# A change to a kernel

A Trainium2 kernel in raw Bass. Each change is traced through the code before it is run; then its result is given, and at the end why.

## The inputs

From the reference program:

~~~python
D_MODEL = 1024
BATCH = 1
SEQ = 256
DEPTH = 2
MEM_LEN = 256
N_EVEN = (DEPTH + 1) // 2
N_ODD = DEPTH // 2
MIX_WIDTH = D_MODEL
A_WIDTH = MIX_WIDTH // 2
A_CONV = 3
B_WIDTH = MIX_WIDTH - A_WIDTH
POOL_WINDOWS = (2, 4, 8, 16)
B_GROUP = B_WIDTH // len(POOL_WINDOWS)
IN_COLS = 3 * A_WIDTH + B_WIDTH
C_CONV = 31
XATTN_HEADS = 4
XATTN_HEAD_DIM = D_MODEL // XATTN_HEADS
D_FF = ((8 * D_MODEL // 3 + 255) // 256) * 256
N_EXPERTS = 8
TOP_K = 2
D_FF_EXPERT = 7 * D_MODEL // 2
EPS = 1e-6
DEPTH_2 = 1
CHUNK = 64
Q_BLOCK = 128
MEM_HEADS = 4
MEM_DIM = D_MODEL // MEM_HEADS
FOX_DIM = 64
FOX_W = D_MODEL // 4
FOX_HEADS = FOX_W // FOX_DIM
DIFF_QK_DIM = 32
DIFF_V_DIM = 2 * DIFF_QK_DIM
DIFF_W = D_MODEL // 4
DIFF_HEADS = DIFF_W // DIFF_V_DIM
HGRN_DIM = 128
HGRN_W = D_MODEL - FOX_W - DIFF_W
HGRN_HEADS = HGRN_W // HGRN_DIM
MIX_W = FOX_W + DIFF_W + HGRN_W
IN_SIZES = (FOX_W, FOX_W, FOX_W, FOX_HEADS, DIFF_W, DIFF_W, DIFF_W, HGRN_W, HGRN_W, HGRN_W, HGRN_W)
def setup_inputs(seed=0):
    out = dict(first_inputs(seed))
    for name, value in second_inputs(seed + 1).items():
        if name != "x":
            out[name + "_2"] = value
    return out
def setup_inputs(seed=0):
    import zlib
    import numpy as np
    out = dict(_drawn_inputs(seed))
    spreads = {}
    factors = {'xa_norm': 5.349,
     'lam_q2_2': 4.048,
     'lam_k2_2': 6.62,
     'diff_norm_g_2': 10.045,
     'hgrn_norm_g_2': 8.0,
     'fox_fb_2': 3.204,
     'lam_q1_2': 5.918,
     'lam_k1_2': 2.672}
    for name, (base, spread) in spreads.items():
        noise = np.random.default_rng([zlib.crc32(name.encode()), seed]).standard_normal(out[name].shape)
        drawn = base * np.exp(spread * noise) if base else spread * noise
        out[name] = jnp.asarray(drawn.astype(out[name].dtype))
    for name, factor in factors.items():
        out[name] = (out[name] * factor).astype(out[name].dtype)
    return out
~~~

## The kernel

This version passes the check below. Parts that the changes do not touch are left out, as marked.

~~~python
from contextlib import ExitStack
import numpy as np
import concourse.bass as bass
from concourse import mybir
F32 = mybir.dt.float32
F32R = mybir.dt.float32r
I32 = mybir.dt.int32
ALU = mybir.AluOpType
ACT = mybir.ActivationFunctionType
X = mybir.AxisListType.X
P = 128
T = 256
HALVES = T // P
D = 1024
KC = D // P
PANEL = 512
HALF = KC * PANEL // 2
SLOTS = 3
SPLITS = 3
# ... lines 20 to 25 left out
TAPS_ON_PE = 2
# ... lines 27 to 79 left out
def _unit(name, weight, c0, n, columns, src, layer=0):
# ... lines 81 to 83 left out
    src = "memory" if tag == "B" else "x"
# ... lines 85 to 121 left out
MOES = {
# ... lines 123 to 145 left out
def program(nc, ins, const_in, out):
    ctx = ExitStack()
    with ctx:
# ... lines 149 to 151 left out
        def S(name):
            if name not in sems:
                sems[name] = ctx.enter_context(nc.semaphore(name))
            return sems[name]
        ring = sb("ring", [P, 7, HALF])
        w_high = sb("w_high", [P, SPLITS, HALF], F32R)
        w_low = sb("w_low", [P, SPLITS, HALF], F32R)
        parts = sb("parts", [P, 3 * KC * P], F32R)
        x_high, x_low = (parts[:, i * D:(i + 1) * D].rearrange("p (k t) -> p k t", t=P) for i in range(2))
        h_high, h_low = (parts[:, 2 * D + i * 512:2 * D + (i + 1) * 512].rearrange("p (k t) -> p k t", t=P) for i in range(2))
        const = sb("const", [P, RESIDENT])
        H = sb("H", [P, HALVES, D])
        XS = sb("XS", [P, HALVES, D])
# ... lines 165 to 172 left out
        ps = ctx.enter_context(nc.psum_tensor("ps", [P, 8, 512], F32))
# ... lines 174 to 178 left out
        def w_(off, *shape):
            n = int(np.prod(shape))
            v = work[:, off:off + n]
            if len(shape) == 2:
                return v.rearrange("p (a b) -> p a b", b=shape[1])
            if len(shape) == 3:
                return v.rearrange("p (a b c) -> p a b c", b=shape[1], c=shape[2])
            return v
# ... lines 187 to 195 left out
        def vec(name, r=0):
            a = VEC_AT[name] + r
            return cols[:, a:a + 1]
# ... lines 199 to 206 left out
        ssq, var, std, rstd, rstd16 = sm(2), sm(2), sm(2), sm(2), sm(2)
# ... lines 208 to 228 left out
        RK = gates[:, 72:106].rearrange("p (a e) -> p a e", e=17)
        CBS = gates[:, 106:118].rearrange("p (a e) -> p a e", e=6)
        GS = gates[:, 118:122]
# ... lines 232 to 253 left out
        FACTOR = {"ffn": (w_(1024, T), w_(1280, 2, P)), "gate": (w_(4352, T), w_(4608, 2, P))}
# ... lines 255 to 295 left out
        landed, landed_count = [], {}
# ... lines 297 to 323 left out
        def wait_panel(eng, i):
            s, v = landed[i]
            eng.wait_ge(S(f"landed{s}"), v)
# ... lines 327 to 348 left out
        def moe_sem(k, name):
            return S(f"moe{k}_{name}")
        @block.sync
        def _(sync):
            def load(i, wait):
# ... lines 354 to 356 left out
                for where, src in pieces:
# ... lines 358 to 362 left out
                    sync.dma_start(dst, src).then_inc(S(f"landed{slot(i)}"), 16)
            def experts(k, source):
                c = MOES[k]
                slots, halves = c["slots"], stream(c)
                sync.sem_inc(moe_sem(k, "split"), slots)
                def group(g, turn):
                    for j, (kind, chunk, half) in enumerate(halves):
                        sync.wait_ge(moe_sem(k, "split"), turn * len(halves) + (j + 1))
                        src = source(kind, g, chunk, half)
                        dst = ring[:, j % slots, :].rearrange("p (k n) -> p k n", n=src.shape[2])
                        sync.dma_start(dst, src).then_inc(moe_sem(k, f"landed{j % slots}"), 16)
# ... lines 374 to 376 left out
                turns = sync.value_load(count[0:1, k - 1:k], min_val=c["groups"], max_val=2 * c["groups"])
# ... lines 378 to 382 left out
                if k == 1:
                    sync.wait_ge(moe_sem(k, "split"), turns * len(halves) + slots)
            last = {0: 0, 1: 10, 2: 14, 3: 36, 4: 46}
            n_dense = moe1_panel
            sync.dma_start(H[:, :, :], ins["x"][0].rearrange("(a p) d -> p a d", p=P)).then_inc(S("x_loaded"), 16)
# ... lines 388 to 412 left out
        def _(pool):
# ... lines 414 to 424 left out
            def memory(turns, name):
                pool.wait_ge(S("turned"), 4 * turns)
                pool.dma_start(XS[:, :, :], ins[name][0].rearrange("(a p) d -> p a d", p=P)).then_inc(S("memory_loaded"), 16)
            loads = {0: 0, 1: 0}
            def row(b, src):
                if loads[b]:
                    pool.wait_ge(S(f"brow{b}_used"), loads[b])
                loads[b] += 1
                pool.dma_start(brow[:, b, :], src).then_inc(S(f"brow{b}_loaded"), 16)
            def expert_rows(k, source, ready, value, dst):
                pool.wait_ge(S(ready), value)
                pool.dma_start(row_store[k].rearrange("(a p) d -> p a d", p=P), source[:, :, :]).then_inc(S("rows_stored"), 16)
                if k == 2:
                    pool.wait_ge(S("xs_ready"), 6)
# ... lines 439 to 443 left out
                turns = pool.value_load(count[0:1, k - 1:k], min_val=MOES[k]["groups"], max_val=2 * MOES[k]["groups"])
                with pool.Fori(0, turns) as it:
                    pool.wait_ge(moe_sem(k, "outputs_by_act"), it + 1)
                    pool.sem_inc(S("rows_asked"), 1)
                    pool.indirect_dma_start(sums[k], bass.IndirectOffsetOnAxis(add_at[:, 0:1], 0), expert_out[:, :], None,
                                            compute_op=ALU.add).then_inc(moe_sem(k, "rows_added"), 16)
                    pool.wait_ge(moe_sem(k, "rows_wanted"), it + 1)
                    pool.sem_inc(S("rows_asked"), 1)
                    pool.indirect_dma_start(expert_in[:, :], None, row_store[k], bass.IndirectOffsetOnAxis(rows_at[:, 0:1], 0))\
                        .then_inc(moe_sem(k, "rows_loaded"), 16)
                pool.wait_ge(moe_sem(k, "rows_added"), turns * 16 + 16)
                pool.sem_inc(S("rows_asked"), 1)
# ... lines 456 to 488 left out
            pool.dma_start(out[0].rearrange("(a p) d -> p a d", p=P), H[:, :, :]).then_inc(S("levels_loaded"), 16)
            pool.wait_ge(S("levels_loaded"), 32)
        @block.tensor
        def _(pe):
# ... lines 493 to 763 left out
            memory_projections("B", "xs_ready", 3)
# ... lines 765 to 789 left out
            def route(k, ready, value, src):
# ... lines 791 to 794 left out
                E, G = MOES[k]["experts"], MOES[k]["groups"]
# ... lines 796 to 816 left out
                mm(ps[:, 5, 16:16 + G], ONES, SEL[:, 1, 0:G], start=False, stop=True).then_inc(S("ranks_ready"), 1)
            def experts(k, x):
# ... lines 819 to 834 stand in the diff
                        last = mm(ps[:, 7, 0:FILLED + 1], PR[:, tc, :], CBS[:, tc, :], start=(tc == 0), stop=(tc == 1))
                    last.then_inc(moe_sem(k, "rows_found"), 1)
                def turn_rows(turn):
# ... lines 838 to 840 left out
                    last.then_inc(moe_sem(k, "gathered"), 1)
                def turn_picks():
                    pe.wait_ge(S("last_picked"), k)
                    for tc in range(2):
                        last = nc.tensor.transpose(ps[:, 7, T + tc * P:T + (tc + 1) * P], PR[:, tc, :], IDENT)
# ... lines 846 to 855 left out
                        .then_inc(S("scattered"), 1)
                pe.sem_inc(moe_sem(k, "read"), SPLITS)
# ... lines 858 to 864 stand in the diff
                        for fb in range(4):
                            last = nc.tensor.transpose(ps[:, 4, fb * P:(fb + 1) * P], HID[:, fb, :], IDENT)
                        last.then_inc(moe_sem(k, "hidden_turned"), 1)
                    for j, (kind, ch, half) in enumerate(halves):
                        pe.wait_ge(moe_sem(k, "split"), it * N + (j + 1 + NS))
                        wh, wl = w_high[:, j % SPLITS, :], w_low[:, j % SPLITS, :]
                        if j == N - 4:
                            turn_rows(it + 1)
                        if j == N - 3:
                            turn_hidden(C - 1)
                        if kind == "down":
                            if half == 0:
                                if ch == 0:
                                    pe.wait_ge(moe_sem(k, "outputs_by_act"), it + 1)
                                pe.wait_ge(moe_sem(k, "hidden_split"), it * C + (ch + 1))
# ... lines 880 to 886 left out
                        else:
                            bank = 0 if kind == "gate" else 1
                            if half == 0:
                                pe.wait_ge(moe_sem(k, "silu" if kind == "gate" else "gated"), it * C + (ch + 1))
                            for f in range(4):
                                kc, o = 4 * half + f, f * PANEL
                                last = product(ps[:, bank, :], (x_high[:, kc, :], x_low[:, kc, :]),
                                               (wh[:, o:o + PANEL], wl[:, o:o + PANEL]),
                                               start=(kc == 0), stop=(kc == KC - 1))
                        last.then_inc(moe_sem(k, "read"), 1)
                        for t in range(C - 1):
                            if j == chunk_at(t) + 5:
# ... lines 899 to 904 stand in the diff
                pe.wait_ge(S("added"), 4 * k)
            route(1, None, None, None)
            experts(1, XS)
            turn(H, "h_ready", 1)
# ... lines 909 to 914 left out
            def fox_scores():
                evicted("fqk")
                for tc in range(2):
                    for place, h in enumerate(HEAD_ORDER):
# ... lines 919 to 925 left out
                        else:
                            o = ps[:, 5 + place // 2, place % 2 * T:place % 2 * T + T]
                            mm(o, q, FQK[p0:p0 + 64, 2 + h // 2, :], start=True, stop=False)
# ... lines 929 to 935 stand in the diff
                        p0, keys = 64 * (h % 2) + 32 * which, (tc + 1) * P
                        n, bank = (P, 4 + 3 * (place // 2)) if tc == 0 else (T, 5 + place // 2)
# ... lines 938 to 944 stand in the diff
                for place in range(4):
# ... lines 946 to 998 left out
            project("fqk", first=True)
# ... lines 1000 to 1006 stand in the diff
            turn_map(1)
            project("dqk", halves=(1,))
            attend_map(1, FV)
            turn_keys()
# ... lines 1011 to 1017 stand in the diff
            diff_scores(1)
# ... lines 1019 to 1027 left out
            attend_map(2, DV)
            evicted("hf")
# ... lines 1030 to 1036 stand in the diff
                if lv + 2 < 8:
                    level_spans(lv + 2)
# ... lines 1039 to 1049 left out
            turn(XS, "xs_ready", 5)
# ... lines 1051 to 1053 left out
            attention("C", 2, H, "h_ready", 2)
            route(2, "h_ready", 3, H)
            experts(2, H)
        @block.scalar
        def _(act):
            A = nc.scalar.activation
            n_ = {"sq": 0, "sqrt": 0, "turn": 0, "high": 0, "ln": 0}
# ... lines 1061 to 1073 left out
            def layer_norm(src=H):
# ... lines 1075 to 1082 left out
            def rms(src, ready, n, junk=XS, shared=True):
                squares(src, ready, n, junk, shared)
                root()
            def columns(dst, gain, banks=(4, 5)):
                n_["turn"] += 1
                act.wait_ge(S("turned"), 4 * n_["turn"] - 2)
                for kc in range(4):
                    src = ps[:, 4 + kc // 2, kc % 2 * T:kc % 2 * T + T]
                    if gain is None:
                        last = A(dst[:, kc, :], src, ACT.Copy)
                    else:
                        last = A(dst[:, kc, :], src, ACT.Copy, scale=vec(gain[0], gain[1] + kc))
                    if kc % 2:
                        last.then_inc(S("columns_by_act"), 1)
            def columns_high(gain, half=None):
                if half != 1:
                    n_["turn"] += 1
                for kc in range(KC) if half is None else range(4 * half, 4 * half + 4):
# ... lines 1101 to 1103 left out
                    if gain is None:
                        last = A(XT_high[:, kc, :], src, ACT.Copy)
# ... lines 1106 to 1109 left out
            def highs(end):
                while n_["high"] < end:
                    q = n_["high"]
                    wait_panel(act, pieces_split[q][0])
                    if q >= SPLITS:
                        act.wait_ge(S("parts_read"), q - SPLITS + 1)
                    A(half_tile(q, w_high), half_source(q), ACT.Copy).then_inc(S("parts_high"), 1)
# ... lines 1117 to 1121 left out
            def take_columns(name, dst):
                u = UNIT[name]
                unit_ready(act, u)
                A(dst, PAIRS[u % 2].rearrange("p a (b t) -> p (a b) t", t=T), ACT.Copy).then_inc(S(f"unit_read{u % 2}"), 1)
# ... lines 1126 to 1133 left out
            def map_columns(n):
                act.wait_ge(S("probs_turned"), n)
                A(MAPS_T[n][0], ps[:, 4:6, :].rearrange("p a (b t) -> p (a b) t", t=T), ACT.Copy).then_inc(S("probsT_by_act"), 1)
# ... lines 1137 to 1157 left out
            def attention(tag, a, gain, ready):
                def softmax_pair(p):
                    for tc in range(2):
                        act.wait_ge(S("pair_bias"), 4 * a + 2 * p + tc + 1)
                        for g in range(2):
                            j = 4 * tc + 2 * p + g
                            last = A(PROB[:, tc, 2 * p + g, :], ps[:, 4 + 2 * p + tc, g * T:g * T + T], ACT.Exp, bias=nbias[:, j:j + 1],
                                     scale=(1.0 / 16 if tag == "C" else rstd16[:, tc:tc + 1]), accum_out=den[:, j:j + 1])
# ... lines 1166 to 1200 left out
            A(cols[:, 0:VEC_ROWS], ps[:, 0, 0:VEC_ROWS], ACT.Copy).then_inc(S("cols_ready"), 1)
# ... lines 1202 to 1211 left out
            for g in range(4):
                last = A(w_(10240, KC, T)[:, 4 + g, :], ps[:, 4 + g // 2, g % 2 * T:g % 2 * T + T], ACT.Copy,
                         scale=vec("ev_pool_scale", g))
# ... lines 1215 to 1220 left out
            rms(H, "h_updated", 2)
            act.wait_ge(S("small_loaded"), 16 * 10)
            A(router_parts[1][:, :, 0:8], router1, ACT.Copy)
            A(router_parts[2][:, :, 0:16], router, ACT.Copy).then_inc(S("router_by_act"), 1)
# ... lines 1225 to 1241 left out
            rms(H, "ffn_added", 2, junk=w_(6144, HALVES, D))
            highs(halves_to("value0"))
            for j in range(2):
# ... lines 1245 to 1247 left out
                for b in range(4):
                    last = A(w_(2304, 4, T)[:, b, :], w_(3328, 4, T)[:, b, :], ACT.Sigmoid, bias=vec("od_pw1_b", 8 + 4 * j + b))
# ... lines 1250 to 1255 left out
            for b in range(TAPS_ON_PE):
                for k in range(CONV):
# ... lines 1258 to 1260 left out
                    A(w_(5376, DIAGONALS, P)[:, i % DIAGONALS, :], IDENT, ACT.Copy,
                      scale=vec("od_dw_w", KC * k + KC - TAPS_ON_PE + b)).then_inc(S("diagonal_ready"), 1)
            act.wait_ge(S("diagonal_used"), TAPS_ON_PE * CONV)
            for b in range(TAPS_ON_PE):
                kc = KC - TAPS_ON_PE + b
                last = A(w_(2304, KC, T)[:, kc, :], ps[:, 4 + b, 0:T], ACT.Identity, bias=vec("od_dw_b", kc))
# ... lines 1267 to 1269 left out
            for kc in range(KC):
                A(w_(0, KC, T)[:, kc, :], w_(2304, KC, T)[:, kc, :], ACT.Silu, scale=vec("od_ln_g", kc), bias=vec("od_ln_b", kc))
                last = A(XT_high[:, kc, :], w_(2304, KC, T)[:, kc, :], ACT.Silu, scale=vec("od_ln_g", kc), bias=vec("od_ln_b", kc))
                if kc % 2:
# ... lines 1274 to 1287 stand in the diff
                def outputs(turn):
                    act.wait_ge(moe_sem(k, "read"), turn * N + SPLITS)
                    act.wait_ge(moe_sem(k, "rows_added"), turn * 16 + 16)
                    A(expert_out.rearrange("p (a n) -> p a n", a=2), ps[:, 2:4, :], ACT.Copy).then_inc(moe_sem(k, "outputs_by_act"), 1)
# ... lines 1292 to 1301 stand in the diff
                    def hidden_high(ch):
                        act.wait_ge(moe_sem(k, "hidden_turned"), it * C + (ch + 1))
                        A(h_parts[ch % 2][0], ps[:, 4, :].rearrange("p (k t) -> p k t", t=P), ACT.Copy)\
# ... lines 1305 to 1310 stand in the diff
                                silu(ch)
                            if j == chunk_at(ch) + 8:
                                hidden_high(ch)
# ... lines 1314 to 1322 stand in the diff
                E = MOES[k]["experts"]
                A(LOGIT_ROWS[0:2 * E, :], ps[0:2 * E, 4, 0:T], ACT.Copy).then_inc(S("logit_rows"), 1)
            columns_high(("od_norm_moe", 0), 0)
            columns_high(("od_norm_moe", 0), 1)
            squares(H, "h_updated", 4, XS, True)
            logit_rows(1)
# ... lines 1329 to 1334 stand in the diff
            layer_norm()
            highs(halves_to("fqk", 1))
# ... lines 1337 to 1343 left out
            A(FQK[:, 0:2, :], PAIRS[u % 2][:, 0, :].rearrange("p (b t) -> p b t", t=T), ACT.Copy, scale=0.125)
            A(FQK[:, 2:4, :], PAIRS[u % 2][:, 1, :].rearrange("p (b t) -> p b t", t=T), ACT.Copy).then_inc(S(f"unit_read{u % 2}"), 1)
# ... lines 1346 to 1348 left out
            step(A(ffa, ffa, ACT.Exp, scale=-1.0))
# ... lines 1350 to 1356 left out
            step(A(LF, LF, ACT.Exp, scale=-1.0))
            A(LF, LF, ACT.Ln, bias=1.0).then_inc(S("log1p_ready"), 1)
            A(KR, PAIRS[u % 2], ACT.Sigmoid, scale=-1.0).then_inc(S("recurrent_keys"), 1)
# ... lines 1360 to 1364 left out
            A(KH, ps[:, 4:6, :].rearrange("p a (b t) -> p (a b) t", t=T), ACT.Copy).then_inc(S("keys_columns"), 1)
# ... lines 1366 to 1396 left out
            layer_norm()
            columns_high(None)
# ... lines 1399 to 1404 stand in the diff
        def _(dve):
            V = nc.vector
            step = Steps(dve, S("vector_step"))
            n_ = {"sq": 0, "rt": 0, "xs": 0, "turn": 0, "act": 0, "halves": 0, "ln": 0, "b0": 0, "b1": 0}
            MUL, ADD, SUB = ALU.mult, ALU.add, ALU.subtract
            def rsqrt(dst=None, src=None):
                n_["rt"] += 1
                dve.wait_ge(S("deviation_ready"), n_["rt"])
                step(V.reciprocal(dst if dst is not None else rstd, src if src is not None else std))
            def factor(junk=XS):
                n_["sq"] += 1
                step(V.tensor_tensor_reduce(out=junk[:, 1, :], in0=H[:, 1, :], in1=H[:, 1, :], scale=1.0, scalar=0.0,
# ... lines 1417 to 1419 left out
            def factor_rows(name):
                row, rows = FACTOR[name]
                for tc in range(2):
                    last = V.tensor_scalar(rows[:, tc, :], ONES, rstd[:, tc:tc + 1], None, MUL)
# ... lines 1424 to 1427 left out
            def rms(src, dst, eps, gain=None):
                n_["sq"] += 1
                if src is H:
                    step(V.tensor_tensor_reduce(out=dst[:, 1, :], in0=src[:, 1, :], in1=src[:, 1, :], scale=1.0, scalar=0.0,
# ... lines 1432 to 1435 left out
                g = None if gain is None else row(gain)
                for tc in range(2):
                    if gain is None:
                        last = V.tensor_scalar(dst[:, tc, :], src[:, tc, :], rstd[:, tc:tc + 1], None, MUL)
                    else:
                        last = V.scalar_tensor_tensor(dst[:, tc, :], src[:, tc, :], rstd[:, tc:tc + 1], g, MUL, MUL)
                if gain is not None:
                    use_row(gain, last)
                    dve.sem_inc(S("xs_ready"), 1)
                else:
                    last.then_inc(S("xs_ready"), 1)
            def columns(dst, gain):
# ... lines 1448 to 1450 left out
                for kc in range(4, 8):
# ... lines 1452 to 1454 left out
                    else:
                        last = V.tensor_scalar(dst[:, kc, :], src, vec(gain[0], gain[1] + kc), None, MUL)
                    if kc % 2:
                        last.then_inc(S("columns_by_vector"), 1)
            def columns_low(gain, half=None):
                if half != 1:
                    n_["turn"] += 1
                for kc in range(KC) if half is None else range(4 * half, 4 * half + 4):
# ... lines 1463 to 1465 left out
                    src, high = ps[:, 4 + kc // 2, kc % 2 * T:kc % 2 * T + T], XT_high[:, kc, :].bitcast(F32)
                    if gain is None:
                        last = V.tensor_tensor(XT_low[:, kc, :], src, high, SUB)
                    else:
                        last = V.scalar_tensor_tensor(XT_low[:, kc, :], src, vec(gain[0], gain[1] + kc), high, MUL, SUB)
# ... lines 1471 to 1500 left out
            def use_row(b, last):
                last.then_inc(S(f"brow{b}_used"), 1)
                dve.wait_ge(S(f"brow{b}_used"), n_[f"b{b}"])
            def row(b):
                n_[f"b{b}"] += 1
                dve.wait_ge(S(f"brow{b}_loaded"), 16 * n_[f"b{b}"])
                return brow[:, b, :]
            def layer_norm(signal, src=H):
# ... lines 1509 to 1524 left out
                dve.sem_inc(S(signal), 1)
# ... lines 1526 to 1542 left out
            def map_scores(tc):
# ... lines 1544 to 1546 left out
            def attention(tag, a, gain):
# ... lines 1548 to 1568 left out
                def attended_low(h):
                    dve.wait_ge(S("attended_high"), 4 * a + h + 1)
                    V.tensor_tensor(XT_low[:, 2 * h:2 * h + 2, :], ps[:, 4 + h, :].rearrange("p (b t) -> p b t", t=T),
                                    XT_high[:, 2 * h:2 * h + 2, :].bitcast(F32), SUB).then_inc(S("attended_low"), 1)
# ... lines 1573 to 1651 left out
            dve.sem_inc(S("pooled"), 1)
# ... lines 1653 to 1660 left out
            dve.sem_inc(S("h_updated"), 1)
            attention("A", 0, ("xa_norm", 0))
            dve.sem_inc(S("h_updated"), 1)
# ... lines 1664 to 1681 left out
            def ffn_hidden(f):
# ... lines 1683 to 1688 left out
                V.tensor_tensor(f_parts(FL), F, f_parts(FH).bitcast(F32), SUB).then_inc(S("ffn_hidden_split"), 1)
# ... lines 1690 to 1721 left out
            for j in range(2):
# ... lines 1723 to 1730 left out
                dve.sem_inc(S("gate_scaled"), 1)
# ... lines 1732 to 1739 left out
                for b in range(4):
                    last = V.scalar_tensor_tensor(inner[:, b, :], inner[:, b, :], vec("od_pw1_b", 4 * j + b),
# ... lines 1742 to 1744 left out
                if j == 0:
                    rms(XS, XS, EPS)
                    lows(halves_to("value1"))
            columns(XT, ("xa_norm_mem", 8))
            for k in range(CONV):
                for kc in range(KC - TAPS_ON_PE):
                    wv = vec("od_dw_w", KC * k + kc)
                    if k == 0:
                        last = V.tensor_scalar(CO[:, kc, :], HC[:, kc, 0:T], wv, vec("od_dw_b", kc), MUL, ADD)
# ... lines 1754 to 1756 left out
            dve.sem_inc(S("features_by_vector"), 1)
# ... lines 1758 to 1761 left out
            step(V.tensor_tensor(CO, CO, rep(MEAN), SUB))
# ... lines 1763 to 1767 left out
            for kc in range(KC):
# ... lines 1769 to 1771 left out
                last = V.tensor_tensor(XT_low[:, kc, :], SQ[:, kc, :], XT_high[:, kc, :].bitcast(F32), SUB)
# ... lines 1773 to 1775 left out
            b = row(0)
            use_row(0, V.tensor_tensor(H[:, :, :], H[:, :, :], b.rearrange("p (a n) -> p a n", a=1).broadcast_to([P, 2, D]), ADD))
# ... lines 1778 to 1783 left out
            dve.sem_inc(S("h_updated"), 1)
            attention("B", 1, ("xa_norm", 8))
            dve.sem_inc(S("h_updated"), 1)
            def first_best(values, a, n, best, pick, tmp):
# ... lines 1788 to 1790 left out
                step(V.tensor_tensor(tmp, values, v3(best), ALU.is_equal))
                step(V.tensor_tensor(tmp, tmp, iom, MUL))
                step(V.tensor_reduce(VI[:, 0:a], tmp, X, ALU.min))
                step(V.tensor_tensor(pick, iom, v3(VI[:, 0:a]), ALU.is_equal))
            def remove(values, pick):
                step(V.scalar_tensor_tensor(values, pick, -REMOVED, values, MUL, ADD))
            def ranks(k):
                c = MOES[k]
                G, M = c["groups"], c["members"]
                dve.wait_ge(S("ranks_ready"), k)
                r = ps[:, 5, 0:16].rearrange("p (a e) -> p a e", e=8)[:, :, 0:G]
                step(V.scalar_tensor_tensor(RK[:, :, 0:G], r, 1.0, SEL[:, :, 0:G], ADD, MUL))
                step(V.tensor_scalar(RK[:, :, 0:G], RK[:, :, 0:G], -1.0, None, ADD))
                V.tensor_scalar(RK[:, :, G:2 * G], RK[:, :, 0:G], -float(P), None, ADD)
                V.memset(RK[:, :, 2 * G:2 * G + 1], -1.0)
                V.memset(CB[:, :, 2 * G * M:(2 * G + 1) * M], 0.0)
                V.tensor_copy(CB[:, :, G * M:2 * G * M], CB[:, :, 0:G * M])
# ... lines 1808 to 1813 stand in the diff
                N, NS = len(halves), c["slots"]
                PR, HID, SG = w_(0, 2, P), w_(1536, PANEL), w_(2048, PANEL)
                iota = c_("iota")
                def pick(turn):
                    for tc in range(2):
                        V.tensor_copy(CBS[:, tc, 0:M], CB[:, tc, bass.ds(turn * M, M)])
                        last = V.tensor_scalar(PR[:, tc, :], iota, RK[:, tc, bass.ds(turn, 1)], None, ALU.is_equal)
                    last.then_inc(moe_sem(k, "picked"), 1)
                def pick_last(turn):
# ... lines 1823 to 1830 stand in the diff
                def places():
                    V.tensor_scalar(next_at[:, :], ps[:, 7, FILLED:FILLED + 1], UNFILLED, SPARE, ADD, ALU.min)
# ... lines 1833 to 1844 left out
                def outputs_low():
                    dve.wait_ge(S("last_outputs"), k)
                    V.tensor_tensor(y_low.rearrange("p (a n) -> p a n", a=2), ps[:, 2:4, :],
                                    y_high.bitcast(F32).rearrange("p (a n) -> p a n", a=2), SUB)\
                        .then_inc(S("outputs_by_vector"), 1)
                def add(i):
                    dve.wait_ge(S("scattered"), 4 * (k - 1) + (i + 1))
                    d = dst[:, i // 2, i % 2 * 512:(i % 2 + 1) * 512]
# ... lines 1853 to 1864 stand in the diff
                        m = ch // c["chunks"]
                        V.scalar_tensor_tensor(HID, ps[:, 1, :], GS[:, m:m + 1], SG, MUL, MUL).then_inc(moe_sem(k, "gated"), 1)
                    def hidden_low(ch):
                        dve.wait_ge(moe_sem(k, "hidden_high"), it * C + (ch + 1))
                        V.tensor_tensor(h_parts[ch % 2][1], ps[:, 4, :].rearrange("p (k t) -> p k t", t=P),
                                        h_parts[ch % 2][0].bitcast(F32), SUB).then_inc(moe_sem(k, "hidden_split"), 1)
                    for j in range(N):
                        if j == PICK_AT:
                            pick(it + 1)
                        if j == MOVE_AT:
                            move_places(it)
                        if j == ROWS_AT + 3:
                            rows_wanted(it + 1)
# ... lines 1878 to 1880 left out
                            if j == chunk_at(ch) + 8:
                                hidden_low(ch)
# ... lines 1883 to 1891 stand in the diff
                dve.wait_ge(S("rows_back"), 16 * k)
                for i in range(4):
                    add(i)
                dve.wait_ge(S("added"), 4 * k)
            columns_low(("od_norm_moe", 0), 1)
            factor()
            dve.wait_ge(S("const_loaded"), 16)
            step(V.tensor_scalar(IOM, c_("iota")[:, 0:16], -99.0, None, ADD))
# ... lines 1900 to 1912 left out
            step(V.tensor_tensor(SEL, e8(O0), e8(O1), ADD))
            dve.sem_inc(S("chosen"), 1)
# ... lines 1915 to 1925 stand in the diff
            r3 = lambda t, n: t.rearrange("p (a n) -> p a n", n=1).broadcast_to([P, 2, n])
# ... lines 1927 to 1930 left out
            experts(1, H)
            dve.sem_inc(S("moe_done"), 1)
# ... lines 1933 to 1936 left out
            g = row(1)
            for tc in range(2):
                last = V.scalar_tensor_tensor(H[:, tc, :], H[:, tc, :], rstd[:, tc:tc + 1], g, MUL, MUL)
            use_row(1, last)
# ... lines 1941 to 1949 left out
            step(V.tensor_tensor(nlam, lame[:, 1:2], lame[:, 0:1], SUB))
# ... lines 1951 to 1961 left out
            step(V.tensor_tensor(logf_fox, logf_fox, ffa, SUB))
            V.tensor_scalar(minus_logf, logf_fox, -1.0, None, MUL).then_inc(S("fox_log"), 1)
# ... lines 1964 to 1974 stand in the diff
                step(last)
# ... lines 1976 to 1983 left out
            V.scalar_tensor_tensor(LF, PAIRS[u % 2], 0.0, LF, ALU.min, SUB).then_inc(S(f"unit_read{u % 2}"), 1)
            lows(halves_to("dv"))
            dve.wait_ge(S("small_attended"), 1)
            V.tensor_copy(XS[:, :, 0:256], ps[:, 7, :].rearrange("p (a n) -> p a n", a=2)).then_inc(S("small_read"), 1)
# ... lines 1988 to 1991 left out
            lows(halves_to("hq"))
# ... lines 1993 to 1999 stand in the diff
                                                      mask, MUL, ADD)
                return last
            step(masked_map(0))
            dve.sem_inc(S("diff_map"), 1)
# ... lines 2004 to 2006 left out
            use_row(0, masked_map(1))
            dve.sem_inc(S("diff_map"), 1)
# ... lines 2009 to 2041 left out
            lows(halves_to("hg"))
# ... lines 2043 to 2049 stand in the diff
                V.tensor_scalar(dss, dss, 1.0 / d, LN_EPS, MUL, ADD).then_inc(S("variance_ready"), 1)
            def head_scale(src, d, gain, extra):
# ... lines 2052 to 2061 left out
            for lv in range(8):
# ... lines 2063 to 2065 left out
                if lv == 3:
                    head_variance(h4(OD), h4(XS[:, :, 512:768]), 64)
# ... lines 2068 to 2076 left out
            V.tensor_tensor(OH, OH, HG, MUL).then_inc(S("xs_ready"), 1)
            dve.wait_ge(S("xs_ready"), 5)
# ... lines 2079 to 2092 left out
            V.tensor_scalar(XS[:, :, :], H[:, :, :], ALPHA, None, MUL).then_inc(S("xs_ready"), 1)
# ... lines 2094 to 2104 left out
            dve.sem_inc(S("chosen"), 1)
# ... lines 2106 to 2120 left out
            dve.sem_inc(S("moe_done"), 1)
# ... lines 2122 to 2141 left out
~~~

## The check

Each version is built for the chip and then run in the instruction-level simulator with its race detector on. The run must end, and the outputs must be finite and agree with the reference within bounds. A version can fail by a data race, a semaphore race, a deadlock, NaN or inf, wrong values, a read of memory that it has not written, or a refusal by the build. The simulator fills memory that was never written with NaN and refuses most reads of bytes that still belong to an earlier tile.

## Change 1, to the kernel above

~~~diff
--- before.py
+++ after.py
@@ -819,16 +819,17 @@
                 c = MOES[k]
                 M, NS, C, halves = c["members"], c["slots"], c["members"] * c["chunks"], stream(c)
                 N = len(halves)
-                PR, HID = w_(0, 2, P), w_(1536, 4, P)
+                PR, PR_SCALED, HID = w_(0, 2, P), w_(256, 2, P), w_(1536, 4, P)
                 def gather(turn):
                     pe.wait_ge(moe_sem(k, "picked"), turn + 1)
                     for tc in range(2):
                         mm(ps[:, 7, 0:FILLED + 1], PR[:, tc, :], CBS[:, tc, :], start=(tc == 0), stop=(tc == 1))
                     for kc in range(KC):
                         for tc in range(2):
-                            last = mm(ps[:, 5 + kc // 4, kc % 4 * P:kc % 4 * P + P], x[:, tc, kc * P:(kc + 1) * P],
-                                      PR[:, tc, :], start=(tc == 0), stop=(tc == 1))
-                    last.then_inc(moe_sem(k, "gathered"), 1)
+                            last = mm(ps[:, kc // 2, kc % 2 * P:kc % 2 * P + P], H[:, tc, kc * P:(kc + 1) * P],
+                                      (PR_SCALED if k == 1 else PR)[:, tc, :], start=(tc == 0), stop=(tc == 1))
+                        if kc % 2:
+                            last.then_inc(S("first_gathered"), 1)
                 def find_rows(turn):
                     pe.wait_ge(moe_sem(k, "picked"), turn + 1)
                     for tc in range(2):
@@ -858,7 +859,7 @@
                 gather(0)
                 pe.wait_ge(S("turns_ready"), k)
                 turns = pe.value_load(count[0:1, k - 1:k], min_val=c["groups"], max_val=2 * c["groups"])
-                with pe.Fori(0, turns) as it:
+                def a_turn(it):
                     pe.wait_ge(moe_sem(k, "gathered_split"), it + 1)
                     def turn_hidden(ch):
                         pe.wait_ge(moe_sem(k, "gated"), it * C + (ch + 2))
@@ -899,6 +900,9 @@
                                 turn_hidden(t)
                         if j == ROWS_AT:
                             find_rows(it + 1)
+                a_turn(0)
+                with pe.Fori(1, turns) as it:
+                    a_turn(it)
                 turn_picks()
                 for i in range(4):
                     scatter(i)
@@ -929,7 +933,7 @@
                             mm(o[:, 0:P], first, upto, start=False, stop=False)
                             mm(o[:, P:T], first, ones, start=False, stop=False)
                             last = mm(o[:, P:T], second, upto, start=False, stop=True)
-                    last.then_inc(S("fox_scores"), 1)
+                    last.then_inc(S("map_scores"), 1)
             def diff_scores(which):
                 for tc in range(2):
                     for place, h in enumerate(HEAD_ORDER):
@@ -938,7 +942,7 @@
                         o = ps[:, bank, place % 2 * n:place % 2 * n + n]
                         last = mm(o, DQK[p0:p0 + 32, h // 2, tc * P:(tc + 1) * P], DQK[p0:p0 + 32, 2 + h // 2, 0:keys],
                                   start=True, stop=True)
-                    last.then_inc(S("diff_scores"), 1)
+                    last.then_inc(S("map_scores"), 1)
             def turn_map(n):
                 first, second = MAPS[n]
                 pe.wait_ge(S("probs_ready"), 2 * n)
@@ -1000,7 +1004,7 @@
             project("fv")
             project("hf", halves=(0,))
             fox_sums()
-            pe.wait_ge(S("fox_sums_read"), 1)
+            pe.wait_ge(S("small_read"), 1)
             fox_scores()
             project("hf", halves=(1,))
             project("dqk", halves=(0,))
@@ -1011,7 +1015,7 @@
             project("dv")
             evicted("dqk")
             pe.wait_ge(S("keys_columns"), 1)
-            pe.wait_ge(S("small_read"), 1)
+            pe.wait_ge(S("small_read"), 2)
             diff_scores(0)
             project("hq", halves=(0,))
             pe.wait_ge(S("diff_map"), 1)
@@ -1030,7 +1034,7 @@
             pe.wait_ge(S("levels_loaded"), 16)
             level_spans(0)
             project("hg", halves=(1,))
-            pe.wait_ge(S("small_read"), 2)
+            pe.wait_ge(S("small_read"), 3)
             level_spans(1)
             evicted("hi")
             for lv in range(8):
@@ -1274,14 +1278,28 @@
                     last.then_inc(S("columns_by_act"), 1)
             highs(halves_to("pw2_1"))
             attention("B", 1, ("xa_norm", 8), ("h_updated", 3))
+            def first_high(k, j):
+                act.wait_ge(moe_sem(k, f"landed{j}"), 16)
+                act.wait_ge(moe_sem(k, "read"), j + 1)
+                A(w_high[:, j, :], ring[:, j, :], ACT.Copy).then_inc(moe_sem(k, "high"), 1)
             def experts(k):
                 c = MOES[k]
                 NS, C, halves = c["slots"], c["members"] * c["chunks"], stream(c)
                 N = len(halves)
                 SG = w_(2048, PANEL)
                 uses = {q: sum(1 for j in range(N) if j % NS == q) for q in range(NS)}
+                def first_gathered_high():
+                    for p in range(4):
+                        act.wait_ge(S("first_gathered"), 4 * (k - 1) + p + 1)
+                        src = ps[:, p, 0:2 * P].rearrange("p (k t) -> p k t", t=P)
+                        if k == 1:
+                            for i in range(2):
+                                last = A(x_high[:, 2 * p + i, :], src[:, i, :], ACT.Copy, scale=vec("od_norm_moe", 2 * p + i))
+                        else:
+                            last = A(x_high[:, 2 * p:2 * p + 2, :], src, ACT.Copy)
+                        last.then_inc(S("first_gathered_high"), 1)
                 def gathered_high(turn):
-                    act.wait_ge(moe_sem(k, "gathered"), turn + 1)
+                    act.wait_ge(moe_sem(k, "gathered"), turn)
                     for b in range(2):
                         last = A(x_high[:, 4 * b:4 * b + 4, :], ps[:, 5 + b, :].rearrange("p (k t) -> p k t", t=P), ACT.Copy)
                     last.then_inc(moe_sem(k, "gathered_high"), 1)
@@ -1292,10 +1310,10 @@
                 def last_outputs_high():
                     act.wait_ge(moe_sem(k, "read"), turns * N + SPLITS)
                     A(y_high.rearrange("p (a n) -> p a n", a=2), ps[:, 2:4, :], ACT.Copy).then_inc(S("last_outputs"), 1)
-                gathered_high(0)
+                first_gathered_high()
                 act.wait_ge(S("turns_ready"), k)
                 turns = act.value_load(count[0:1, k - 1:k], min_val=c["groups"], max_val=2 * c["groups"])
-                with act.Fori(0, turns) as it:
+                def a_turn(it):
                     def silu(ch):
                         act.wait_ge(moe_sem(k, "read"), it * N + (chunk_at(ch) + 2 + SPLITS))
                         A(SG, ps[:, 0, :], ACT.Silu).then_inc(moe_sem(k, "silu"), 1)
@@ -1305,6 +1323,8 @@
                             .then_inc(moe_sem(k, "hidden_high"), 1)
                     for j in range(N):
                         if j == EMPTY_AT:
+                            if isinstance(it, int):
+                                act.wait_ge(moe_sem(k, "gathered_split"), 1)
                             outputs(it)
                         for ch in range(C):
                             if j == chunk_at(ch) + 4:
@@ -1314,9 +1334,14 @@
                         if j == N - 1:
                             gathered_high(it + 1)
                             hidden_high(C - 1)
+                        if isinstance(it, int) and j < SPLITS:
+                            continue
                         act.wait_ge(moe_sem(k, f"landed{j % NS}"), it * (16 * uses[j % NS]) + 16 * (j // NS + 1))
                         act.wait_ge(moe_sem(k, "read"), it * N + (j + 1))
                         A(w_high[:, j % SPLITS, :], ring[:, j % NS, :], ACT.Copy).then_inc(moe_sem(k, "high"), 1)
+                a_turn(0)
+                with act.Fori(1, turns) as it:
+                    a_turn(it)
                 last_outputs_high()
             def logit_rows(k):
                 act.wait_ge(S("logits_ready"), 2 * k - 1)
@@ -1329,6 +1354,8 @@
             root()
             act.wait_ge(S("exp_wanted"), 1)
             A(PAIRW[:, 1, :], PAIRW[:, 0, :], ACT.Exp).then_inc(S("exp_ready"), 1)
+            for j in range(SPLITS):
+                first_high(1, j)
             experts(1)
             rms(H, "moe_done", 1, shared=False)
             highs(halves_to("fqk", -1))
@@ -1399,6 +1426,8 @@
             logit_rows(2)
             act.wait_ge(S("logits_ready"), 4)
             A(LG, ps[:, 5, 32:64].rearrange("p (a e) -> p a e", e=16), ACT.Sigmoid).then_inc(S("router_by_act"), 1)
+            for j in range(SPLITS):
+                first_high(2, j)
             experts(2)
             layer_norm(XS)
         @block.vector
@@ -1808,6 +1837,9 @@
                 step(V.tensor_reduce(CMAX, ps[:, 5, 16:16 + G], X, ALU.max))
                 step(V.tensor_scalar(CMAX, CMAX, float(P), float(G), ALU.is_gt, MUL))
                 V.tensor_scalar(count[:, k - 1:k], CMAX, float(G), None, ADD).then_inc(S("turns_ready"), 1)
+            def first_low(k, j):
+                dve.wait_ge(moe_sem(k, "high"), j + 1)
+                V.tensor_tensor(w_low[:, j, :], ring[:, j, :], w_high[:, j, :].bitcast(F32), SUB).then_inc(moe_sem(k, "split"), 1)
             def experts(k, dst):
                 c = MOES[k]
                 M, C, halves = c["members"], c["members"] * c["chunks"], stream(c)
@@ -1823,8 +1855,19 @@
                     for tc in range(2):
                         last = V.tensor_scalar(PR[:, tc, :], iota, RK[:, tc, bass.ds(turn, 1)], None, ALU.is_equal)
                     last.then_inc(S("last_picked"), 1)
+                def first_gathered_low():
+                    for p in range(4):
+                        dve.wait_ge(S("first_gathered_high"), 4 * (k - 1) + p + 1)
+                        src = ps[:, p, 0:2 * P].rearrange("p (k t) -> p k t", t=P)
+                        for i in range(2):
+                            kc = 2 * p + i
+                            if k == 1:
+                                V.scalar_tensor_tensor(x_low[:, kc, :], src[:, i, :], vec("od_norm_moe", kc), x_high[:, kc, :].bitcast(F32), MUL, SUB)
+                            else:
+                                V.tensor_tensor(x_low[:, kc, :], src[:, i, :], x_high[:, kc, :].bitcast(F32), SUB)
+                    V.tensor_copy(GS[:, 0:M], ps[:, 7, 0:M]).then_inc(moe_sem(k, "gathered_split"), 1)
                 def gathered_low(turn):
-                    dve.wait_ge(moe_sem(k, "gathered_high"), turn + 1)
+                    dve.wait_ge(moe_sem(k, "gathered_high"), turn)
                     V.tensor_tensor(x_low[:, :, :], ps[:, 5:7, :].rearrange("p b (k t) -> p (b k) t", t=P),
                                     x_high[:, :, :].bitcast(F32), SUB)
                     V.tensor_copy(GS[:, 0:M], ps[:, 7, 0:M]).then_inc(moe_sem(k, "gathered_split"), 1)
@@ -1853,12 +1896,24 @@
                     V.tensor_tensor(d, d, ps[:, 5 + i % 2, :], ADD).then_inc(S("added"), 1)
                 dve.sem_inc(moe_sem(k, "silu"), 1)
                 dve.sem_inc(moe_sem(k, "gated"), 1)
+                if k == 1:
+                    for tc in range(2):
+                        V.tensor_scalar(w_(256, 2, P)[:, tc, :], iota, RK[:, tc, 0:1], rstd[:, tc:tc + 1], ALU.is_equal, MUL)
                 pick(0)
-                gathered_low(0)
+                for j in range(2):
+                    first_low(k, j)
+                first_gathered_low()
+                first_low(k, 2)
                 places()
+                if k == 1:
+                    g = row(0)
+                    for tc in range(2):
+                        last = V.scalar_tensor_tensor(XS[:, tc, :], H[:, tc, :], rstd[:, tc:tc + 1], g, MUL, MUL)
+                    use_row(0, last)
+                    dve.sem_inc(S("xs_ready"), 1)
                 dve.wait_ge(S("turns_ready"), k)
                 turns = dve.value_load(count[0:1, k - 1:k], min_val=c["groups"], max_val=2 * c["groups"])
-                with dve.Fori(0, turns) as it:
+                def a_turn(it):
                     def hidden_rows(ch):
                         dve.wait_ge(moe_sem(k, "read"), it * N + (chunk_at(ch) + 4 + SPLITS))
                         dve.wait_ge(moe_sem(k, "silu"), it * C + (ch + 2))
@@ -1883,9 +1938,14 @@
                         if j == N - 1:
                             hidden_low(C - 1)
                             gathered_low(it + 1)
+                        if isinstance(it, int) and j < SPLITS:
+                            continue
                         dve.wait_ge(moe_sem(k, "high"), it * N + (j + 1))
                         V.tensor_tensor(w_low[:, j % SPLITS, :], ring[:, j % NS, :], w_high[:, j % SPLITS, :].bitcast(F32), SUB)\
                             .then_inc(moe_sem(k, "split"), 1)
+                a_turn(0)
+                with dve.Fori(1, turns) as it:
+                    a_turn(it)
                 pick_last(turns - 1)
                 picks_ready()
                 outputs_low()
@@ -1915,11 +1975,6 @@
             step(V.tensor_tensor(PAIRW[:, 0, :], V1[:, 0:2], V0[:, 0:2], SUB))
             rsqrt()
             V.tensor_tensor(PAIRW[:, 0, :], PAIRW[:, 0, :], rstd, MUL).then_inc(S("exp_wanted"), 1)
-            g = row(0)
-            for tc in range(2):
-                last = V.scalar_tensor_tensor(XS[:, tc, :], H[:, tc, :], rstd[:, tc:tc + 1], g, MUL, MUL)
-            use_row(0, last)
-            dve.sem_inc(S("xs_ready"), 1)
             dve.wait_ge(S("exp_ready"), 1)
             step(V.tensor_scalar(PAIRW[:, 2, :], PAIRW[:, 1, :], 1.0, None, ADD))
             step(V.reciprocal(PAIRW[:, 2, :], PAIRW[:, 2, :]))
@@ -1964,11 +2019,11 @@
             lows(halves_to("dqk", -1))
             cs = ffa
             dve.wait_ge(S("fox_sums"), 1)
-            V.tensor_copy(cs, ps[:, 7, 496:504].rearrange("p (a e) -> p a e", e=4)).then_inc(S("fox_sums_read"), 1)
-            dve.wait_ge(S("fox_sums_read"), 1)
+            V.tensor_copy(cs, ps[:, 7, 496:504].rearrange("p (a e) -> p a e", e=4)).then_inc(S("small_read"), 1)
+            dve.wait_ge(S("small_read"), 1)
             masks = row(0).rearrange("p (k a t) -> p k a t", k=2, a=2)
             for tc in range(2):
-                dve.wait_ge(S("fox_scores"), tc + 1)
+                dve.wait_ge(S("map_scores"), tc + 1)
                 for place, h in enumerate(HEAD_ORDER):
                     last = V.scalar_tensor_tensor(MAPS[1][tc][:, place, :], map_scores(tc)[:, place // 2, place % 2, :], cs[:, tc, h:h + 1],
                                                   masks[:, 0, tc, 0:(tc + 1) * P], ADD, ADD)
@@ -1993,7 +2048,7 @@
             def masked_map(which):
                 n = 2 + which
                 for tc in range(2):
-                    dve.wait_ge(S("diff_scores"), 2 * which + tc + 1)
+                    dve.wait_ge(S("map_scores"), 2 * which + tc + 3)
                     mask = masks[:, 1, tc:tc + 1, 0:(tc + 1) * P].broadcast_to([P, 2, (tc + 1) * P])
                     for a in range(2):
                         last = V.scalar_tensor_tensor(MAPS[n][tc][:, 2 * a:2 * a + 2, :], map_scores(tc)[:, a, :, :], 32.0 ** -0.5,
@@ -2043,7 +2098,7 @@
             dve.wait_ge(S("small_attended"), 2)
             OD, OH = XS[:, :, 256:512], XS[:, :, 512:1024]
             V.tensor_copy(OD, ps[:, 7, :].rearrange("p (a n) -> p a n", a=2)).then_inc(S("small_read"), 1)
-            dve.wait_ge(S("small_read"), 2)
+            dve.wait_ge(S("small_read"), 3)
             def head_variance(src, scratch, d):
                 step(V.tensor_tensor(scratch, src, src, MUL))
                 step(V.tensor_reduce(dss, scratch, X, ADD))
~~~

### Trace

1. Hunks in order.
- PE `gather`: adds `PR_SCALED` at work columns 256:512. Output moves from banks 5,6 to banks 0..3, 256 columns each. Moving operand is `PR_SCALED` for k=1, stationary operand is `H`. Signals `first_gathered` four times instead of `gathered` once.
- PE loop: body becomes `a_turn`, called with 0, then `Fori(1, turns)`.
- PE maps: `fox_scores` and `diff_scores` become `map_scores`; `fox_sums_read` joins `small_read`, so later waits become 2 and 3.
- ACT: `first_high` (ring to `w_high`, slots 0..2), `first_gathered_high`, `gathered_high` threshold `turn`, turn 0 peeled with a `gathered_split` wait, j<3 skipped.
- DVE: `first_low`, `first_gathered_low`, `PR_SCALED` written, the `XS` normalisation moved into `experts`, turn 0 peeled, semaphore renames.

2. Is the k=1 gather the same function? Before: `XS = H * rstd * g`, gathered by a 0/1 `PR`. Now `PR_SCALED` = (iota is_equal RK) times `rstd[:, tc]`, and tokens are the contracted partitions of both operands, so rstd multiplies the right index. The output is [feature, slot], and the gain is per output partition: `scale=vec("od_norm_moe", 2 * p + i)` on ACT, `vec("od_norm_moe", kc)` with `MUL, SUB` on DVE. Router columns use the same vector from offset 0. For k=2, `experts(2, H)` already gathered `H` unscaled. The values agree up to rounding.

3. Who writes `PR_SCALED` before PE reads it? The DVE writes it just before `pick(0)`, whose last instruction raises `picked`; the DVE queue is strict FIFO and PE waits `picked` >= 1. `rstd` comes from stepped `rsqrt()`, and `RK[:, :, 0:G]` is stepped in `ranks`. Two fp32 pointer scalars share a dtype, as the Trainium skill's Vector scalar-operand page requires. Columns 256:512 sit between `PR` (0:256) and `HID` (1536 on); the placement of `expert_in` and other work tiles is in left-out lines, so overlap there cannot be read off.

4. PSUM for the first gather. kc 0,1 go to bank 0 columns 0:128 and 128:256; kc 6,7 to bank 3. Would the second group's start=True spoil the first? The group of kc=0 is complete (tc 0 and 1) before kc=1 starts, and the Trainium skill's PSUM page states that `first_mm` clears bits, not data. `first_gathered` fires after each odd kc, so ACT reads bank p while PE may write p+1: different banks. DVE reads bank p only after `first_gathered_high` reaches 4(k-1)+p+1, so ACT has left that bank. k=1 values are 1..4, k=2 values 5..8, matching.

5. Who last used banks 0..3? The preceding projections are consumed into `H` before the router can finish; `picked` comes after that chain. Afterwards PE's gate matmul writes bank 0 in turn 0 only after `gathered_split` >= 1, raised by the `GS` copy behind all `x_low` reads.

6. `outputs(0)` on ACT reads `ps[:, 2:4, :]` on `read` >= 0*N+3, which PE's bare `sem_inc` meets at once. Could it collide with the DVE still reading banks 2,3? The added `act.wait_ge(moe_sem(k, "gathered_split"), 1)` precedes it when `it` is an int. PE's down matmul waits `outputs_by_act` >= 1. Columns 256:512 of those banks keep older data, as the whole bank did before. Ordered on both sides.

7. Counts for `gathered`. `gather(0)` no longer raises it; `turn_rows(1)` in turn 0 raises it to 1, and `gathered_high(1)` waits 1. It raises `gathered_high` to 1; `gathered_low(1)` waits 1 and takes `gathered_split` to 2, since the first was raised by `first_gathered_low`. PE turn 1 waits 2. Turn t continues as t+1. The last trip leaves one surplus, as before.

8. First three weights. `first_high(j)` waits `landed{j}` >= 16 and `read` >= j+1; the loop formula at it=0 is 16*(0+1)=16 and j+1. Slots: `j % SPLITS` = j; ring `j % NS` = j provided NS >= 3, and the entries of `MOES` are left out. `first_low` waits `high` >= j+1 and raises `split`; PE's first wait is 1+NS, then 2+NS, 3+NS. Both peeled loops skip j<3, and j=3 waits `high` >= 4, `read` >= 4. In turn 1, `high` >= N+1: counts stay N per turn.

9. Is `w_high` free that early? The Trainium skill says a sequencer increment is no completion signal, and `read` += 3 is a bare `sem_inc`. Formerly ACT also waited for the gather matmuls. Now ACT's `first_high(1)` follows `squares(H, "h_updated", 4, ...)` and `logit_rows(1)`, which waits `logits_ready`, raised by PE matmuls fed by the updated `H`. The dense matmuls that last read `w_high` complete in order before those. For k=2 the wait `logits_ready` >= 4 does it. `w_low` follows `high`.

10. Deadlock? ACT waits `read`, which PE raises after `route`; `route` needs `chosen`, which DVE raises before `exp_wanted`, and ACT raises `exp_ready` before `first_high(1)`. DVE runs pick(0), first_low 0,1, which need ACT's first_high only; then ACT's gathered highs, which need PE `gather(0)`, which needs `picked`. `first_low(2)` needs `high` = 3, already issued. No return edge.

11. Moved `XS`. Its consumers for later turns go through `expert_rows`, waiting on `xs_ready`, still raised after `use_row` waits for the final write. ACT's `outputs(0)` needs `rows_added` >= 16 from the pool, possibly behind `xs_ready`; DVE reaches `xs_ready` without needing `outputs(0)`. Other lines between the old and new place that use `row(0)` would be among left-out lines 1927 to 1930.

12. `pick(1)` in turn 0 overwrites `PR` and `CBS`: DVE has passed `first_gathered_high`, which follows every gather matmul. `places()` reads bank 7 after the same chain.

13. Renames. `map_scores`: fox 1,2; diff(0) 3,4; diff(1) 5,6. Waits: tc+1 = 1,2; 2*which+tc+3 = 3,4 then 5,6. `small_read`: sums copy 1, first attended copy 2, second 3; PE waits 1, 2, 3; DVE waits 1 and 3. One engine raises each. Names removed: three; added: three, so the semaphore count holds.

14. Peeling: `bass.ds(1, 1)` with an int is as in `pick(0)`; `last` in PE's `a_turn` is bound in the printed branch before use, the down branch being left out. `Fori(1, turns)` runs turns-1 trips, keeping totals at turns*N for `last_outputs_high`.

15. No fault stands. The riskiest new access is ACT's `outputs(0)` on banks 2,3 beside the DVE's first gather reads; the added `gathered_split` wait closes it. Remaining doubt is work columns 256:512 and left-out waits. A pass is expected.

Verdict before the run: it passes the check (chance of passing: 86 in 100).

### Result

The version passed the check. It also gave the right result on a Trainium2 chip.

## Why change 1 passed

A near version failed with a data race:

~~~text
PsumBankConflict: PSUM bank conflict (core 0): Activation READ(ps) and the earlier DVE READ(ps) both use PSUM bank 2, partitions 0-31, and nothing orders them: the earlier instruction is DVE instruction #1406 and engine Activation is only synchronized with DVE instructions through #1398.
Prior Instruction I-12980 : DVE TensorTensor out=[dt.float32r@parts_set+1664:[[3072, 128], [1, 128]]] in=[dt.float32@ps_set+1152:[[4096, 128], [1, 128]], dt.float32@parts_set+640:[[3072, 128], [1, 128]]] op=AluOpType.subtract 
[cut]
~~~

From that version to this one:

~~~diff
--- before.py
+++ after.py
@@ -1324,4 +1324,6 @@
                     for j in range(N):
                         if j == EMPTY_AT:
+                            if isinstance(it, int):
+                                act.wait_ge(moe_sem(k, "gathered_split"), 1)
                             outputs(it)
                         for ch in range(C):
~~~

The easiest place to break was turn 0 on ACT. `outputs` reads `ps[:, 2:4, :]`, while the DVE's `first_gathered_low` reads banks 0 to 3. For k = 2, ACT's waits inside `outputs` do not cover that: `read` >= SPLITS is met by PE's bare `pe.sem_inc(moe_sem(k, "read"), SPLITS)`, and `rows_added` is raised, in the printed lines, by the pool (the first 16 are in left-out lines), whose printed wait for k == 2, `xs_ready` >= 6, is met by an increment that the DVE makes before the gather.

The near version lacks only `act.wait_ge(moe_sem(k, "gathered_split"), 1)` under `if isinstance(it, int):`. Its message shows the gap. The DVE subtract reads `ps` from element 1152, which is bank 2 at column 128. It writes `parts` at 1664 and also reads it at 640: `x_low` and `x_high` for kc 5. Being a TensorTensor, it is the k == 2 branch. The ACT read's full line is cut, but the repair's only wait stands before `outputs` in turn 0, and no other read in ACT's printed turn 0 touches bank 2, so it is `outputs(0)`. ACT was synchronized only through DVE #1398, and the subtract is #1406.

The added wait needs the increment on the `GS` copy, issued after every subtract on the DVE queue. The deciding rule comes from the message (same bank, same partitions, nothing orders them); the Trainium skill's PSUM page agrees, counting reads against reads as collisions. Why k = 1 was not reported is likely the moved `xs_ready`, through the pool's `rows_added`; the arguments that would show it are left out.

The trace in hindsight. Step 6 decided it: it asked whether ACT's `outputs(0)` could meet the DVE's reads of banks 2 and 3, and closed this with the `gathered_split` wait. Step 15 named the same pair as the riskiest access, which the near version's message confirms. Steps 3, 5, 8 and 11 leaned on left-out lines: the placement of work columns 256:512, the last users of banks 0 to 3, NS >= 3, and the arguments of `expert_rows`. The pass settles these for the simulated run, and the chip gave the right result in its own run.

To carry over. When a PSUM result moves to banks that another engine also reads, list every reader of those banks in the first trip and find the wait that orders each pair, two reads included; a threshold met by a bare `sem_inc`, with no covering wait or drain before it, does not order them.
